# A change to a kernel

A Trainium2 kernel in raw Bass. Each change is traced through the code before it is run; then its result is given, and at the end why.

## The inputs

From the reference program:

~~~python
D_MODEL = 1024
BATCH = 1
SEQ = 512
DEPTH = 1
MEM_LEN = 256
RMS_EPS = 1e-6
RW_HEADS = 8
RW_HEAD_DIM = 64
RW_WIDTH = RW_HEADS * RW_HEAD_DIM
DECAY_LORA = 64
AAA_LORA = 64
LNX_EPS = 64e-5
L2_EPS = 1e-12
SW_HEADS = 8
SW_KV_HEADS = 2
SW_GROUP = SW_HEADS // SW_KV_HEADS
SW_HEAD_DIM = 64
SW_WIDTH = SW_HEADS * SW_HEAD_DIM
SW_KV_WIDTH = SW_KV_HEADS * SW_HEAD_DIM
WINDOW = 128
BLOCK = 128
ROPE_THETA = 10000.0
NEG_INF = -1e30
X_HEADS = 4
X_HEAD_DIM = 128
X_WIDTH = X_HEADS * X_HEAD_DIM
N_BRANCHES = 3
IN_SPLITS = (RW_WIDTH, RW_WIDTH, RW_WIDTH, DECAY_LORA, AAA_LORA, RW_WIDTH,
             SW_WIDTH, SW_KV_WIDTH, SW_KV_WIDTH, SW_WIDTH,
             X_WIDTH, X_WIDTH,
             N_BRANCHES * D_MODEL)
IN_WIDTH = sum(IN_SPLITS)
N_MEM = 256
A_HEADS = 8
HEAD_DIM = 64
A_WIDTH = A_HEADS * HEAD_DIM
IDX_HEADS = 4
IDX_DIM = 64
TOPK_MAX = 256
Q_BLOCK = 128
B_GROUPS = 8
B_WIDTH = D_MODEL - A_WIDTH
CONV_B_WIDTH = 31
MIX_WIDTH = A_WIDTH + B_WIDTH
D_FF = 2816
def setup_inputs(seed=0):
    out = dict(first_inputs(seed))
    for name, value in second_inputs(seed + 1).items():
        if name != "x":
            out[name + "_2"] = value
    return out
def setup_inputs(seed=0):
    import zlib
    import numpy as np
    out = dict(_drawn_inputs(seed))
    spreads = {}
    factors = {'mem_norm_g': 8.0,
     'w2': 3.443,
     'a0': 2.819,
     'k_k': 3.345,
     'lnx_g': 2.698,
     'lnx_b': 8.0,
     'q_norm_g': 8.0,
     'k_norm_g': 8.0,
     'sinks': 8.0,
     'xq_norm_g': 8.0,
     'xk_norm_g': 8.0,
     'norm_mix_g_2': 3.431,
     'conv_b_b_2': 3.574,
     'ln_b_g_2': 5.698,
     'ln_b_b_2': 7.142,
     'norm_cross_g_2': 8.0,
     'norm_mem_g_2': 8.0,
     'norm_ffn_g_2': 3.988,
     'ffn_conv_b_2': 6.032,
     'norm_final_g_2': 2.952}
    for name, (base, spread) in spreads.items():
        noise = np.random.default_rng([zlib.crc32(name.encode()), seed]).standard_normal(out[name].shape)
        drawn = base * np.exp(spread * noise) if base else spread * noise
        out[name] = __import__('jax').numpy.asarray(drawn.astype(out[name].dtype))
    for name, factor in factors.items():
        out[name] = (out[name] * factor).astype(out[name].dtype)
    return out
~~~

## The kernel

This version passes the check below. Parts that the changes do not touch are left out, as marked.

~~~python
import math
from contextlib import ExitStack
import numpy as np
import concourse.bass as bass
from concourse import mybir
P = 128
T = 512
NT = T // P
D = 1024
KD = D // P
M = 256
HD = 64
# ... lines 13 to 19 left out
PB = 8
MASKED = -1e30
# ... lines 22 to 26 left out
COLS = {}
# ... lines 28 to 34 left out
    COLS[_name] = (sum(n for _, n in COLS.values()), _n)
NCOLS = sum(n for _, n in COLS.values())
# ... lines 37 to 43 left out
def constants():
# ... lines 45 to 49 left out
    row, col = i[:, None], i[None, :]
# ... lines 51 to 85 left out
    after = np.where(col > row, MASKED, 0.0)
# ... lines 87 to 92 left out
        self.sem, self.n = sem, 0
    def inc(self, ins):
        ins.then_inc(self.sem, 1)
        self.n += 1
def build(nc, xt, memt, mem2t, weights, cols_d, cst_d, wa2_d, pos_d, pos2_d, out_d):
# ... lines 98 to 103 left out
    with ExitStack() as ctx:
# ... lines 105 to 112 left out
        cols = sb("cols", [P, NCOLS])
# ... lines 114 to 131 left out
        ya, yb, yc = take(4, T), take(4, T), take(4, T)
# ... lines 133 to 138 left out
        memq = mem.rearrange("p a b -> p (a b)").rearrange("p (a b) -> p a b", a=4)
# ... lines 140 to 142 left out
        skd, sv = take(2, T), take(NT, P)
        SP, PT = take(4, T), take(2, T)
# ... lines 145 to 173 left out
        mix = take(8, T)
        q2, qi, kd, kid = take(4, T), take(2, T), take(T), take(T)
        vwi = take(NT, 68)
# ... lines 177 to 221 left out
        def col(name, i=0, n=1, of=cols):
            o, m = COLS[name]
            assert i + n <= m
            return of[:, o + i:o + i + n]
        def con(name, i=0, n=P):
            o, m = CST[name]
            return cst[:, o + i * n:o + (i + 1) * n]
        def tok(t, n=P):
            return slice(t * n, (t + 1) * n)
# ... lines 231 to 236 left out
        v_done, v_read = signal("vbank_done"), signal("vbank_read")
        a_done, a_read = signal("abank_done"), signal("abank_read")
        o_done, o_read = signal("obank_done"), signal("obank_read")
# ... lines 240 to 248 left out
        bias_ready, exp_done, p_ready, pt_ready = (signal(n) for n in ("bias_ready", "exp_done", "p_ready", "pt_ready"))
# ... lines 250 to 263 left out
        operand_ready, sum_done, sum_read, qc_ready = (signal(n) for n in (
# ... lines 265 to 310 left out
        CROSSKV = [(who, n or KD) for who, n in stage_groups("cross kv", "conv norm")]
# ... lines 312 to 322 left out
        for first in (FRONT + 5 * KD, FRONT + 6 * KD, FRONT + 4 * KD, FRONT + 7 * KD, *range(GLU, GLU + 4 * KD, KD),
                      *range(FRONT, FRONT + 4 * KD, KD), *range(GLU + 4 * KD, GLU + 8 * KD, KD)):
# ... lines 325 to 335 left out
        CHUNKS = []
# ... lines 337 to 343 left out
        for first in (GLU - 64, OUT2 + 32, OUT2 + 32 + 64):
# ... lines 345 to 349 left out
        for p in range(NPANEL):
            ids = source[p * PB:(p + 1) * PB]
            parts = [0] + [b for b in range(1, PB) if ids[b] != ids[b - 1] + 1 or ids[b] % PB == 0] + [PB]
# ... lines 353 to 356 left out
        for g, (_, n) in enumerate(groups):
# ... lines 358 to 365 left out
        for m, (_, a, b, at) in enumerate(CHUNKS):
# ... lines 367 to 391 left out
            return bank[4:8] if n % 2 == 0 else bank[0:4]
        def halves_of(a):
            return a[:, 0:HT], a[:, HT:T]
# ... lines 395 to 412 stand in the diff
            for hd in range(4):
                for j in range(2):
                    score = [[(xq[:, hd, tok(2 * j + u_)], km[:, hd, :])] for u_ in range(2)]
                    pv = [(lambda o: o[:, 0:2 * P],
                           [(vm[:, s, tok(hd)], lambda pt, s=s: pt[:, 2 * s * P:2 * (s + 1) * P]) for s in range(2)])]
                    dst = yc[:, hd, tok(j, 2 * P)]
                    jobs.append((M, P ** -0.5, score, None, None, pv, lambda o: o[:, 0:2 * P], dst, dst))
            return jobs
        def sparse_jobs():
            jobs = []
# ... lines 423 to 438 stand in the diff
            for hd in range(4):
                for j in range(2):
                    score = [[(qc[:, 2 * hd + c, tok(2 * j + u_)], k2[:, 2 * hd + c, :]) for c in range(2)] for u_ in range(2)]
                    pv = [(lambda o, c=c: o[:, 2 * c * P:2 * (c + 1) * P],
                           [(v2[:, s, tok(2 * hd + c)], lambda pt, s=s: pt[:, 2 * s * P:2 * (s + 1) * P]) for s in range(2)])
                          for c in range(2)]
                    jobs.append((M, (2 * P) ** -0.5, score, None, None, pv,
# ... lines 446 to 454 stand in the diff
        SPLIT = 14
        POOL_TAPS = TAPS - 1 + SPLIT - 1
        def even_fills(i):
            return 1, 1, 1
        def sparse_fills(i):
            return (1, 1, 1) if i % 2 == 0 else (1, 0, 1)
        def issued(fills, i):
            return sum(sum(fills(k)) for k in range(i + 1))
        block = ctx.enter_context(nc.Block())
        @block.tensor
        def _(pe):
            mm = nc.tensor.matmul
            bufs = {"att": (SP, PT), "sq": kk, "lo": sq}
            def slot(i):
                return bufs["lo"][:, i, :] if i < 4 else bufs["sq"][:, i - 4, :]
# ... lines 470 to 545 left out
            def plain_set(name, n, at={}):
# ... lines 547 to 563 left out
                first = s == 0
# ... lines 565 to 643 left out
            def other_rows(last):
                pe_rows.inc(last)
                pe.wait_ge(pe_rows.sem, pe_rows.n)
            rings = {"v": (2, v_done, v_read), "a": (4, a_done, a_read), "o": (6, o_done, o_read)}
            def take_bank(kind):
                b0, done, read = rings[kind]
                n = state[kind]
                state[kind] += 1
                if n >= 2:
                    pe.wait_ge(read.sem, n - 1)
                return bank[b0 + n % 2]
            def take_pair(kind):
                _, _, read = rings[kind]
# ... lines 657 to 661 left out
            def norm_sums(ones, norms, tiles, n=T, first=0):
                for i in range(norms):
                    o = take_bank("a")
                    for c in range(tiles):
                        state["sq"] += 1
                        pe.wait_ge(sq_ready.sem, state["sq"])
                        s = slot(first + i * tiles + c)
                        last = mm(o[:, 0:n], ones, s[:, 0:n], start=c == 0, stop=c == tiles - 1)
                    a_done.inc(last)
            def norm_total():
                state["total"] += 1
                pe.wait_ge(total_ready.sem, state["total"])
                single("a", con("ones"), slot(0))
            def single(kind, lhsT, rhs, n=T):
# ... lines 676 to 697 stand in the diff
                        att["p"] += 1
                        pe.wait_ge(p_ready.sem, att["p"])
                        o = take_bank("a")
                        pbuf = bufs["att"][0][:, (att["p"] - 1) % 4]
                        for s in range(nk // P):
                            for u_ in range(U):
                                last = nc.tensor.transpose(o[:, (U * s + u_) * P:(U * s + u_ + 1) * P],
# ... lines 705 to 723 stand in the diff
                for n in range(2):
                    for c in range(KD):
                        if g == 0 and n == 0:
                            next_h()
                        last = mm(o[:, n * M:(n + 1) * M], weight(), memg[:, c, :], start=c == 0, stop=c == KD - 1)
# ... lines 729 to 735 left out
            single("a", con("ones"), mem_squares[:, 0, :], M)
            memory_keys(1)
            for n in range(4):
                for _ in dense_tokens_pairs(memg, 2, normed=n == 0):
# ... lines 740 to 742 left out
            work = plain_sets("front sets", 6)
            fill(work, 7 + 2)
            norm_sums(con("ones"), 2, 1, M)
# ... lines 746 to 748 left out
            norm_sums(con("ones"), 2, 1)
            fill(work)
            norm_sums(con("ones"), 2, 1, first=2)
            fill(work, 4 + 7 + 4)
            pe.wait_ge(cst_in.sem, 16)
            norm_sums(con("head_ones"), 2, 1)
            finish(work)
            work = stream([hs])
            fill(work, 3)
            norm_sums(con("head_ones"), 2, 1, first=2)
            finish(work)
            work = dense_tokens_pairs(h, NT)
            fill(work, 4)
            norm_sums(con("head_ones"), 1, 1, first=4)
            finish(work)
            dense(h)
            work = stream([hs] * 20)
            pe.wait_ge(norm_applied.sem, 2 + 4 + 4)
            def decay_sums(i):
                pe.wait_ge(lora_ready.sem, 1)
                single("a", wa2[0:64, tok(i)], lwa[0:64, :])
                single("a", wa2[64:128, tok(i)], lwa[64:128, :])
# ... lines 771 to 790 stand in the diff
            gates_from = state["o"]
            n_ml = n_xx = 0
            pe.wait_ge(head_done.sem, 4)
            for t in range(NT):
                for hb in range(2):
                    it = 2 * t + hb
                    heads = [(4 * hb + j, (4 * hb + j) // 2, 64 * (j % 2)) for j in range(4)]
                    def gram(o, slot_, lhs, rhs):
                        done = []
                        for j, (hd, i, p0) in enumerate(heads):
                            at = (2 * slot_ + j // 2) * P
                            done.append(mm(o[:, j % 2, at:at + P], lhs[p0:p0 + 64, i, tok(t)], rhs[p0:p0 + 64, i, tok(t)],
                                           start=True, stop=True))
                        return done[2:]
                    def chunk_gram(o, slot_, lhs, rhs):
                        done = []
                        for j, (hd, i, p0) in enumerate(heads):
                            at = (2 * slot_ + j // 2) * C
                            for c in range(2):
                                cols_ = tok(2 * t + c, C)
                                last = mm(o[64 * c:64 * c + 64, j % 2, at:at + C], lhs[p0:p0 + 64, i, cols_], rhs[p0:p0 + 64, i, cols_],
# ... lines 812 to 814 left out
                    def chunk_products(o, lhs, rhs, n=C):
                        for j in range(4):
                            for c in range(2):
                                rows = slice(64 * c, 64 * c + 64)
# ... lines 819 to 904 left out
                for c in range(2):
# ... lines 906 to 913 left out
                    for hd in range(8):
                        i, p0 = hd // 2, 64 * (hd % 2)
# ... lines 916 to 918 left out
                    if cc < 7:
                        o = take_bank("v")
                        for hd in range(8):
                            i, p0 = hd // 2, 64 * (hd % 2)
# ... lines 923 to 931 left out
            pe.wait_ge(v_read.sem, state["v"])
# ... lines 933 to 950 left out
            pe.wait_ge(v_read.sem, state["v"])
# ... lines 952 to 956 left out
            work = stream([hs] * 12)
# ... lines 958 to 965 left out
            for t in range(SEL):
                nk = (2 + t) * P
                for hd in range(4):
                    p0 = 64 * (hd % 2)
# ... lines 970 to 973 left out
            for i in range(4):
                single("v", con("rot2"), q2[:, i, :])
                fill(work)
            finish(work)
            pe.wait_ge(rope_done.sem, 6 + 8)
            pe.wait_ge(norm_applied.sem, NA + 1)
            def conv_mean():
# ... lines 981 to 983 left out
                for i in range(4):
                    last = mm(o[:, :], con("ones"), mix[:, 4 + i, :], start=i == 0, stop=i == 3)
                end_group(last)
            def conv_variance():
                o = dense_bank()
                for i in range(4):
                    pe.wait_ge(squares_ready.sem, i + 1)
                    last = mm(o[:, :], con("ones"), slot(i), start=i == 0, stop=i == 3)
                end_group(last)
            def cross_kv():
                for n in range(8):
                    yield from dense_pairs([mem2[:, c, :] for c in range(KD)], M)
# ... lines 996 to 1002 stand in the diff
            for j in range(6):
                for c in range(4):
                    last = mm(bank[2 + j][:, :], weight(), mix[:, c, :], start=c == 0, stop=False)
# ... lines 1006 to 1009 left out
            for j in range(6):
                for c in range(4):
                    last = mm(bank[2 + j][:, :], weight(), mix[:, 4 + c, :], start=False, stop=c == 3)
                end_group(last)
            for j in range(2):
                o = dense_bank()
                for c in range(KD):
                    last = mm(o[:, :], weight(), mix[:, c, :], start=c == 0, stop=c == KD - 1)
# ... lines 1018 to 1021 left out
            def square_sum():
                state["total"] += 1
                pe.wait_ge(total_ready.sem, state["total"])
                sum_done.inc(mm(bank[7][:, :], con("ones"), slot(0), start=True, stop=True))
# ... lines 1026 to 1032 stand in the diff
            def set_begin():
                g = state["group"]
                pe.wait_ge(dense_dve.sem, reads("dve", g - 2))
                if g == start["ffn pairs"] + 1:
                    pe.wait_ge(dense_act.sem, reads("act", g))
                a, b, c, d = set_banks(g - start["ffn pairs"])
                return (a[:, 0:HT], a[:, HT:T], d[:, 0:HT], d[:, HT:T], c[:, 0:HT], b[:, 0:HT], c[:, HT:T])
            pe.wait_ge(a_read.sem, state["a"])
            for n in range(2 * (HF - 1)):
                p1, p2, p3, p4, p5, p6, p7 = set_begin()
                w = [weight() for _ in range(2 * KD)]
                sums = wsum[:, n % 2]
                def product(o, lhs, rhs):
                    for c in range(4):
                        last = mm(o, lhs(c), rhs(c), start=c == 0, stop=c == 3)
                    return last
                def summed(i):
                    pe.wait_ge(wsum_ready.sem, 4 * (SETS + n) + i + 1)
                    return lambda c: sums[:, i, tok(c)]
# ... lines 1052 to 1104 left out
        def _(act):
            fn = nc.scalar.activation
            bufs = {"att": (SP, PT), "sq": kk, "lo": sq}
# ... lines 1108 to 1125 left out
            def norm_squares(srcs, n=T, scales=None, after=None, first=0, applied=None):
                act.wait_ge(norm_applied.sem, st["norm"] if applied is None else applied)
                for i, s in enumerate(srcs, first):
                    if after is not None:
                        act.wait_ge(dense_dve.sem, after + i + 1)
# ... lines 1131 to 1149 left out
            def silu_in(dst):
                o = dense_in()
                n = st["th"]
                if n >= 2:
                    act.wait_ge(silu_done.sem, n - 1)
                do(fn(dst, o[:, :], ACT.Copy, scale=0.5))
                do(fn(thz[:, n % 2], o[:, :], ACT.Tanh, scale=0.5), th_ready)
                dense_act_inc()
                st["th"] += 1
# ... lines 1159 to 1161 left out
            def copy_dense(dst, src, **kw):
                do(fn(dst, src, ACT.Copy, **kw), dense_act)
# ... lines 1164 to 1169 left out
            def gate():
                o = dense_in()
                n = st["gate"]
                st["gate"] += 1
                if n >= 2:
                    act.wait_ge(gate_used.sem, n - 1)
                do(fn(gt[n % 2], o[:, :], ACT.Tanh, scale=0.5), dense_act)
            def read_through(reading, stage_, pairs):
                while reading["done"] < through(stage_, pairs):
# ... lines 1179 to 1185 stand in the diff
                for i in range(n + 2):
                    read_through(reading, stage_, issued(fills, i - 2))
                    if i in before:
                        before[i]()
                    if i < n:
                        nk, scale, score, mask, sinks, *_ = jobs[i]
                        st["p"] += 1
                        act.wait_ge(bias_ready.sem, st["p"])
                        s = (st["p"] - 1) % 4
                        sbuf = bufs["att"][0][:, s]
                        raw_scores = sbuf
                        if mask is None:
                            act.wait_ge(v_done.sem, v_of[i] + 1)
                            raw_scores = bank[2 + v_of[i] % 2]
                        for u_ in range(len(score)):
                            if sinks is not None:
                                do(fn(small[:, s, 6 + u_:7 + u_], sinks[:, u_:u_ + 1], ACT.Exp, bias=small[:, s, 2 + u_:3 + u_], scale=1.0))
                            do(fn(sbuf[:, u_ * nk:(u_ + 1) * nk], raw_scores[:, u_ * nk:(u_ + 1) * nk], ACT.Exp,
                                  bias=small[:, s, 2 + u_:3 + u_], scale=scale, accum_out=small[:, s, 4 + u_:5 + u_]),
                               exp_done if u_ == len(score) - 1 else act_chain)
                    if i >= 2:
                        nk, _, score, *_ = jobs[i - 2]
# ... lines 1208 to 1214 stand in the diff
                        read_through(reading, stage_, issued(fills, i - 1) + fills(i)[0])
                read_through(reading, stage_, 4 * len(stage_))
            def a_read_inc():
                act.sem_inc(a_read.sem, 1)
                a_read.n += 1
            act.dma_start(cols[:, :], cols_d).then_inc(cols_in.sem, 16)
# ... lines 1221 to 1299 left out
            before = {KK_AT: kk_squares}
            for i in range(4):
                before[DECAY_AT[i] + 1] = lambda i=i: decay_tanh(i)
# ... lines 1303 to 1309 stand in the diff
            act.wait_ge(o_read.sem, 24)
            for t in range(NT):
                for hb in range(2):
                    it = 2 * t + hb
                    read_through(reading, GATED, GATE_PAIRS * it)
                    if hb == 0:
                        if t:
                            act.wait_ge(mn_ready.sem, 2 * t)
                        for dst in (bT, aT[:, :, 0:HD], kT, vT):
                            o = a_in()
                            src = o[:, :] if len(dst.shape) == 2 else o[:, :].rearrange("p (h d) -> p h d", h=8)
                            do(fn(dst, src, ACT.Copy), tm_ready)
# ... lines 1322 to 1349 left out
            def added_squares(first):
                act.wait_ge(norm_applied.sem, st["norm"])
                for i, tile in enumerate(PAIRED):
                    act.wait_ge(x_added.sem, first + i + 1)
# ... lines 1354 to 1406 left out
            for i in range(4):
                copy_dense(q2[:, i], dense_in()[:, :])
# ... lines 1409 to 1414 left out
            def conv_squares():
                for i in range(4):
                    act.wait_ge(conv_ready.sem, 3 + i + 1)
                    do(fn(slot(i), mix[:, 4 + i, :], ACT.Square), squares_ready)
# ... lines 1419 to 1422 left out
            def conv_tanh():
                for i in range(4):
                    act.wait_ge(conv_ready.sem, 3 + 4 + i + 1)
                    do(fn(tmp[:, i], mix[:, 4 + i, :], ACT.Tanh, bias=col("ln_b_b", i, of=half), scale=col("ln_b_g", i, of=half)), conv_th)
# ... lines 1427 to 1433 stand in the diff
            act.wait_ge(norm_applied.sem, st["norm"])
            nc.scalar.preload_act_table_set("natural_log_exp_and_others")
            norm_squares([x[:, i, :] for i in range(KD)], after=reads("dve", start["w_out_2"] - 1))
# ... lines 1437 to 1440 left out
            attention(cross_jobs())
# ... lines 1442 to 1448 left out
            def copy_p1(n):
                g = start["ffn pairs"] + n
# ... lines 1451 to 1474 left out
        def _(dve):
            V = nc.vector
            bufs = {"att": (SP, PT), "sq": kk, "lo": sq}
            def slot(i):
                return bufs["lo"][:, i, :] if i < 4 else bufs["sq"][:, i - 4, :]
            def mean_square(i):
                return bb[:, i, :] if i < 4 else kk[:, 1, :]
            st = {"dense": 0, "v": 0, "gate": 0, "o": 0, "rinv": 0, "square": 0, "used": 0, "tap": 0, "att": 0, "exp": 0}
            mine = [g for g, (w, _) in enumerate(groups) if w == "dve"]
# ... lines 1484 to 1486 left out
            def signal_now(sig):
                dve.sem_inc(sig.sem, 1)
                sig.n += 1
# ... lines 1490 to 1493 left out
            def ts1(out, a, s1, o0, sig=dve_chain):
                do(V.tensor_scalar(out, a, s1, None, o0), sig)
            def stt(out, a, s, b, o0, o1, sig=dve_chain):
# ... lines 1497 to 1505 stand in the diff
                dve.wait_ge(dense_done.sem, g + 1)
                st["dense"] += 1
                return bank[g % 2]
            def gated(j, more):
                g = mine[st["dense"]]
                n = st["gate"]
                st["gate"] += 1
# ... lines 1513 to 1515 left out
                signal_now(gate_used)
                if more:
                    tt(partial[j], partial[j], tmp[:, 2], ADD)
            def read_through(reading, stage_, pairs):
                while reading["done"] < through(stage_, pairs):
                    f = reading["todo"].pop(0)
                    if f is not None:
# ... lines 1523 to 1526 left out
            def add_square(i, last=KD - 1, of=None):
                st["square"] += 1
                dve.wait_ge(square_ready.sem, st["square"])
                if i:
                    to, part = (slot(0), slot(i)) if of is None else (of[:, 0, :], of[:, i, :])
# ... lines 1532 to 1582 left out
            def rope_query(i):
                q = memq[:, i, :]
                for u_ in range(2):
                    rotated_sine(tmp[:, 1], q, HD * u_, HD * u_)
                tt(tmp[:, 0], q, trig[:, 1], MUL)
                tt(q, tmp[:, 0], tmp[:, 1], ADD, rope_done)
            def rope_key(s):
                own = slice(HD * s, HD * s + HD)
                for u_ in range(2):
                    rotated_sine(tmp[:, 1], skn, HD * u_, HD * s)
                    tt(tmp[HD * u_:HD * u_ + HD, 0], skn[own, :], trig[own, 1], MUL)
                tt(skd[:, s, :], tmp[:, 0], tmp[:, 1], ADD, rope_done)
            def rope(dst, src):
                tt(tmp[:, 0], src, trig[:, 1], MUL)
                o = v_in()
                tt(tmp[:, 1], o[:, :], trig[:, 0], MUL, v_read)
                tt(dst, tmp[:, 0], tmp[:, 1], ADD, rope_done)
            def rope_keys():
                tt(tmp[:, 0], kraw, trig[:, 1], MUL)
                o = v_in()
                tt(tmp[:, 1], o[:, :], trig[:, 0], MUL, v_read)
# ... lines 1604 to 1610 stand in the diff
                    read_through(reading, stage_, issued(fills, i - 2))
                    if i < n:
# ... lines 1613 to 1619 stand in the diff
                        o3 = o[:, 0:w].rearrange("p (u n) -> p u n", u=U)
                        if mask is None:
                            do(V.reduce_max(mx, o3, AX))
                        else:
                            for u_ in range(U):
                                part = slice(u_ * nk, (u_ + 1) * nk)
                                do(V.tensor_tensor_reduce(bufs["att"][0][:, s, part], o[:, part], mask, 1.0, TAKEN, ADD, MAX,
                                                          mx[:, u_:u_ + 1]), v_read if u_ == U - 1 else dve_chain)
                        if sinks is None:
                            ts1(nb_, mx, -scale, MUL, bias_ready)
                        else:
                            stt(mx, mx, scale, sinks, MUL, MAX)
                            ts1(nb_, mx, -1.0, MUL, bias_ready)
                    if 1 <= i <= n:
                        nk, scale, score, mask, sinks, *_ = jobs[i - 1]
                        U = len(score)
                        s = st["exp"] % 4
                        st["exp"] += 1
                        dve.wait_ge(exp_done.sem, st["exp"])
                        if mask is None:
                            signal_now(v_read)
                        den = small[:, s, 4:4 + U]
                        if sinks is not None:
                            tt(den, den, small[:, s, 6:6 + U], ADD)
                        do(V.reciprocal(small[:, s, 8:8 + U], den))
# ... lines 1645 to 1654 stand in the diff
                        else:
                            tt(dst, o, gate, MUL, o_read)
                    if i in after:
                        after[i]()
                read_through(reading, stage_, 4 * len(stage_))
            dve.wait_ge(cols_in.sem, 16)
            ts1(half[:, :], cols[:, :], 0.5, MUL, halves)
# ... lines 1662 to 1706 left out
            def plain_take(name, n, dst):
# ... lines 1708 to 1711 left out
                def both(o):
# ... lines 1713 to 1751 left out
            for i in range(5):
                ri = rinv_refined(i)
                dst = memq[:, i, :] if i < 4 else skn
# ... lines 1755 to 1757 left out
            def shifted(n):
                dve.wait_ge(raw_ready.sem, n + 1)
                cur, prev = raw[:, n % 2, 1:T + 1], raw[:, n % 2, 0:T]
                dst, m = MIXED[n]
# ... lines 1762 to 1769 left out
            def decay_sums(i):
                assert {4 + i, i} <= set(mixed)
                dve.wait_ge(decay_th.sem, 2 * i + 1)
                half_decay = -0.5 * EXP_HALF
                ts(E[0], E[0], half_decay, half_decay, MUL, ADD)
                dve.wait_ge(cst_in.sem, 16)
                do(V.tensor_tensor_scan(E[1], con("restart", 0, T), E[0], 0.0, MUL, ADD))
                sums = E[1].rearrange("p (c t) -> p c t", t=C)
                tt(gexp[:, i, 0:7], sums[:, 0:7, C - 1], sums[:, 0:7, C // 2 - 1], SUB)
                tt(gexp[:, i, 0:7], gexp[:, i, 0:7], sums[:, 1:8, C // 2 - 1], ADD)
                tt(E[2].rearrange("p (c t) -> p c t", t=C), sums, sums[:, :, C // 2 - 1:C // 2].broadcast_to([P, T // C, C]), SUB)
                dve.wait_ge(decay_th.sem, 2 * i + 2)
                tt(E[3], E[2], E[0], SUB, decay_ready)
                ts(E[5], E[5], 0.5, 0.5, MUL, ADD)
                ts(tmp[:, 0], E[5], -1.0, col("k_a", i), ADD, MUL)
                stt(k[:, i, :], tmp[:, 0], 1.0, k[:, i, :], ADD, MUL)
                stt(E[0], r[:, i, :], col("r_k", i), k[:, i, :], MUL, MUL, rk_ready)
                tt(bb[:, i, :], kk[:, i, :], E[5], MUL)
            def decay_apply(i):
# ... lines 1789 to 1794 left out
                o = v_in()
                tt(bonus[:, i, :], o[:, :], v[:, i, :], MUL, v_read)
                signal_now(head_done)
            def first_decay():
                kk_apply()
                decay_sums(0)
            after = {}
            for i in range(4):
                after[1 + i] = lambda i=i: rope_query(i)
                after[DECAY_AT[i] + 1] = lambda i=i: decay_sums(i)
                after[DECAY_AT[i] + 2] = lambda i=i: decay_apply(i)
            for s in range(2):
                after[5 + s] = lambda s=s: rope_key(s)
            after[KK_AT + 1] = first_decay
            after[10] = lambda: dve.wait_ge(silu_done.sem, 8)
# ... lines 1810 to 1816 stand in the diff
                return a.unsqueeze(1).unsqueeze(1).broadcast_to(b22)
            def f4(a):
                return a.rearrange("p (j b t) -> p b j t", j=2, b=2)
            def product(o, slot_):
                return o[:, :, 2 * slot_ * P:2 * (slot_ + 1) * P].rearrange("p b (j t) -> p b j t", j=2)
            def v_pair():
                st["v"] += 2
                dve.wait_ge(v_done.sem, st["v"])
                return vpair
            def o_pair():
                st["o"] += 2
                dve.wait_ge(o_done.sem, st["o"])
                return opair
            incl = mask4(con("inclT"))
            def chunk4(name, i=0):
                return con(name, i, C).unsqueeze(1).unsqueeze(1).broadcast_to([P, 2, 2, C])
# ... lines 1833 to 1935 left out
            def fast_take(name, n):
# ... lines 1937 to 1939 left out
                def both(o):
# ... lines 1941 to 2046 left out
            def conv_centre():
                o = dense_in()
                for i in range(4):
                    stt(mix[:, 4 + i, :], o[:, :], -1.0 / 512, mix[:, 4 + i, :], MUL, ADD, conv_ready)
                signal_now(dense_dve)
            def conv_scale():
                ri = rinv_in(0)
                for i in range(4):
                    tt(mix[:, 4 + i, :], mix[:, 4 + i, :], ri, MUL, conv_ready)
            def conv_gate():
                for i in range(4):
                    dve.wait_ge(conv_th.sem, i + 1)
                    ts(mix[:, 4 + i, :], mix[:, 4 + i, :], col("ln_b_g", i, of=half), col("ln_b_b", i, of=half), MUL, ADD)
# ... lines 2060 to 2066 stand in the diff
            conv_gate()
            for j in range(KD):
                add_tile(j, 1.0, 6)
                ts1(h[:, j, :], x[:, j, :], col("norm_cross_g", j), MUL, h_ready)
# ... lines 2071 to 2078 left out
            for n in range(FAST):
                fast_take("cross q", n)
                for c in range(2):
                    tt(qc[:, n + 4 * c, :], tmp[:, c], ri, MUL, qc_ready)
                if n + 2 < FAST:
                    fast_weights("cross q", n + 2)
            signal_now(norm_applied)
            after = {i: (lambda i=i: fast_weights("cross o", i // 4, [i % 4])) for i in range(8)}
            after[5] = lambda: (fast_weights("cross o", 1, [1]), fast_operand(oc, 0, 2))
            after[7] = lambda: (fast_weights("cross o", 1, [3]), fast_operand(oc, 2, 2))
# ... lines 2089 to 2108 left out
            def pair_sums(n):
                if n >= 2:
                    dve.wait_ge(dense_done.sem, start["ffn pairs"] + n - 1)
# ... lines 2112 to 2114 left out
            def chunk_sums(m):
                j, k0, k1, at = CHUNKS[m]
# ... lines 2117 to 2120 left out
                elif m % 2 == 0:
                    dve.wait_ge(dense_done.sem, start["ffn pairs"] + 2 * (HF - 1) - 1 + m // 2)
# ... lines 2123 to 2126 left out
            def take_products(c11, c12_c21, c22):
# ... lines 2128 to 2131 left out
                def both(o):
# ... lines 2133 to 2182 left out
            dve.wait_ge(dense_act.sem, reads("act", start["ffn pairs"] - 1))
# ... lines 2184 to 2221 left out
        def _(pool):
# ... lines 2223 to 2226 left out
            dst = [y[:, n] for y in (yc, yb, ya) for n in range(4)]
# ... lines 2228 to 2264 left out
        def _(sp):
# ... lines 2266 to 2283 left out
def kernel(**inputs):
# ... lines 2285 to 2299 left out
    parts = [blocks(a["w_mem_kv"][0]), w_in[17:23], w_in[27:31], w_in[23:27], w_in[31:35]]
# ... lines 2301 to 2318 left out
    cols = np.zeros((P, NCOLS), np.float32)
# ... lines 2320 to 2359 left out
~~~

## The check

Each version is built for the chip and then run in the instruction-level simulator with its race detector on. The run must end, and the outputs must be finite and agree with the reference within bounds. A version can fail by a data race, a semaphore race, a deadlock, NaN or inf, wrong values, a read of memory that it has not written, or a refusal by the build. The simulator fills memory that was never written with NaN and refuses most reads of bytes that still belong to an earlier tile. The race detector takes semaphore waits and drains, with what follows from them, as order. Queue order serves between TensorE's matmuls and transposes, except in the row-tile case below; on another engine it does not order a compute instruction's write after an earlier compute instruction's read, whatever the distance. It also counts as data races, when nothing orders them, two engines on one PSUM bank and 32-partition quadrant, reads included; two matmuls from different row tiles of one tiling mode into one bank and quadrant; and two Pool instructions in which different Q7 cores both read or both write the same 16 partitions, the cores being counted from each operand's start partition. A wait on an engine's compute instruction covers its earlier compute instructions. Most reads of SBUF or PSUM bytes last written under another tensor's name are refused, padding included.

## Change 1, to the kernel above

~~~diff
--- before.py
+++ after.py
@@ -395,18 +395,20 @@
         def window_jobs():
             jobs = []
             for b in range(NT):
-                for pair in range(4):
-                    kv = pair // 2
-                    k0 = max(b - 1, 0) * P
-                    nk = (b + 1) * P - k0
-                    score = [[(memq[64 * u_:64 * u_ + 64, pair, tok(b)], skd[64 * u_:64 * u_ + 64, kv, k0:k0 + nk])]
-                             for u_ in range(2)]
-                    pv = [(lambda o, u_=u_: o[64 * u_:64 * u_ + 64, 0:P],
-                           [(sv[:, k0 // P + s, kv * HD:kv * HD + HD], lambda pt, s=s, u_=u_: pt[:, (2 * s + u_) * P:(2 * s + u_ + 1) * P])
-                            for s in range(nk // P)]) for u_ in range(2)]
-                    mask = con("causal", 1) if b == 0 else con("band", 0, 2 * P)
-                    jobs.append((nk, HD ** -0.5, score, mask, col("sinks", 2 * pair, 2), pv,
-                                 lambda o: o[:, 0:P], yb[:, pair, tok(b)], yb[:, pair, tok(b)]))
+                k0 = max(b - 1, 0) * P
+                nk = (b + 1) * P - k0
+                for kv in range(2):
+                    for u_ in range(2):
+                        rows, pairs = slice(64 * u_, 64 * u_ + 64), slice(2 * kv, 2 * kv + 2)
+                        score = [[(memq[rows, 2 * kv + i, tok(b)], skd[rows, kv, k0:k0 + nk])] for i in range(2)]
+                        pv = [(lambda o, rows=rows: o[rows, 0:2 * P],
+                               [(sv[:, k0 // P + s, kv * HD:kv * HD + HD], lambda pt, s=s: pt[:, 2 * s * P:2 * (s + 1) * P])
+                                for s in range(nk // P)])]
+                        mask = con("causal", 1) if b == 0 else con("band", 0, 2 * P)
+                        head = COLS["sinks"][0] + 4 * kv + u_
+                        jobs.append((nk, HD ** -0.5, score, mask, cols[:, head:head + 3:2], pv,
+                                     lambda o, rows=rows: o[rows, 0:2 * P].rearrange("p (i t) -> p i t", i=2),
+                                     yb[rows, pairs, tok(b)], yb[rows, pairs, tok(b)]))
             return jobs
         def memory_jobs():
             jobs = []
@@ -423,16 +425,16 @@
             for b in range(NT):
                 nk = (b + 1) * P
                 mask = con("causal", 1) if b == 0 else sel[:, b - 1, 0:nk]
-                for pair in range(4):
-                    for us in ([0, 1],) if b < 2 else ([0], [1]):
-                        score = [[(q2[64 * u_:64 * u_ + 64, pair, tok(b)], kd[64 * u_:64 * u_ + 64, 0:nk])] for u_ in us]
-                        n = len(us)
-                        pv = [(lambda o, u_=u_: o[64 * u_:64 * u_ + 64, 0:P],
-                               [(vwi[:, s, 0:HD], lambda pt, s=s, i=i, n=n: pt[:, (n * s + i) * P:(n * s + i + 1) * P])
-                                for s in range(nk // P)]) for i, u_ in enumerate(us)]
-                        lo, hi = 64 * us[0], 64 * us[-1] + 64
-                        jobs.append((nk, HD ** -0.5, score, mask, None, pv, lambda o, lo=lo, hi=hi: o[lo:hi, 0:P],
-                                     mix[lo:hi, pair, tok(b)], None))
+                n = 2 if b < 2 else 1
+                for p0 in range(0, 4, n):
+                    for u_ in range(2):
+                        rows, pairs = slice(64 * u_, 64 * u_ + 64), slice(p0, p0 + n)
+                        score = [[(q2[rows, p0 + i, tok(b)], kd[rows, 0:nk])] for i in range(n)]
+                        pv = [(lambda o, rows=rows, n=n: o[rows, 0:n * P],
+                               [(vwi[:, s, 0:HD], lambda pt, s=s, n=n: pt[:, n * s * P:n * (s + 1) * P]) for s in range(nk // P)])]
+                        jobs.append((nk, HD ** -0.5, score, mask, None, pv,
+                                     lambda o, rows=rows, n=n: o[rows, 0:n * P].rearrange("p (i t) -> p i t", i=n),
+                                     mix[rows, pairs, tok(b)], None))
             return jobs
         def cross_jobs():
             jobs = []
@@ -446,9 +448,19 @@
                                  lambda o: o[:, :].rearrange("p (c t) -> p c t", c=2),
                                  oc[:, 2 * hd:2 * hd + 2, tok(j, 2 * P)], None))
             return jobs
+        def paired_with(j, first):
+            return j >= first and (j - first) % 2 == 0
+        def scored_in(i, n, first):
+            return [j for j in (i,) if j < min(n, first)] + [j for j in (i, i + 1) if paired_with(i, first) and j < n]
+        def weighed_in(i, n, first):
+            return [j for j in (i - 3,) if 0 <= j < first and j < n] + [
+                j for j in (i - 4, i - 3) if paired_with(i - 4, first) and j < n]
+        def taken_in(i, n, first):
+            return [j for j in (i - 4,) if 0 <= j < first and j < n] + [
+                j for j in (i - 5, i - 4) if paired_with(i - 5, first) and j < n]
         v_of_jobs = []
         KK_AT = 13
-        DECAY_AT = (13, 16, 19, 22)
+        DECAY_AT = (13, 17, 19, 22)
         MIXED = [(lwa, 12)] + [(k[:, i, :], 4 + i) for i in range(4)] + [
             (dst[:, i, :], m + i) for i in range(4) for dst, m in ((r, 0), (v, 8))]
         GATE_PAIRS = 12
@@ -676,22 +688,41 @@
                 o = take_bank(kind)
                 rings[kind][1].inc(mm(o[:, 0:n], lhsT, rhs, start=True, stop=True))
             att = {"p": 0, "pt": 0}
-            def attention(jobs, work=iter(()), fills=even_fills, inject={}):
+            def attention(jobs, work=iter(()), fills=even_fills, inject={}, first=99):
                 n = len(jobs)
                 v_of = []
                 v_of_jobs.append(v_of)
-                for i in range(n + 3):
-                    if i < n:
-                        nk, _, score, *_ = jobs[i]
+                def scores(js):
+                    lists, lasts = [], []
+                    for j in js:
+                        nk, _, score, *_ = jobs[j]
                         v_of.append(state["v"])
                         o = take_bank("v")
-                        for u_, parts in enumerate(score):
-                            if u_ and parts[0][0].base_partition() != score[0][0][0].base_partition():
-                                other_rows(last)
-                            for c, (a, b) in enumerate(parts):
-                                last = mm(o[:, u_ * nk:(u_ + 1) * nk], a, b, start=c == 0, stop=c == len(parts) - 1)
+                        lists.append([(o[:, u_ * nk:(u_ + 1) * nk], a, b, c == 0, c == len(parts) - 1)
+                                      for u_, parts in enumerate(score) for c, (a, b) in enumerate(parts)])
+                    for both in zip(*lists):
+                        lasts = [mm(to, a, b, start=s, stop=e) for to, a, b, s, e in both]
+                    for last in lasts:
                         v_done.inc(last)
+                def weighed(js):
+                    lists, lasts = [], []
+                    for j in js:
+                        att["pt"] += 1
+                        pe.wait_ge(pt_ready.sem, att["pt"])
+                        o = take_bank("o")
+                        pt = bufs["att"][1][:, (att["pt"] - 1) % 2]
+                        lists.append([(view(o), vs, ps(pt), s == 0, s == len(parts) - 1)
+                                      for view, parts in jobs[j][5] for s, (vs, ps) in enumerate(parts)])
+                    for both in zip(*lists):
+                        lasts = [mm(to, a, b, start=s, stop=e) for to, a, b, s, e in both]
+                    for last in lasts:
+                        o_done.inc(last)
+                for i in range(n + 3):
+                    ready = weighed_in(i, n, first)
+                    scores(scored_in(i, n, first))
                     fill(work, fills(i)[0])
+                    if len(ready) == 2:
+                        weighed(ready)
                     if 2 <= i <= n + 1:
                         nk, _, score, *_ = jobs[i - 2]
                         U = len(score)
@@ -705,19 +736,11 @@
                                                            pbuf[:, u_ * nk + s * P:u_ * nk + (s + 1) * P], con("ident"))
                         a_done.inc(last)
                     fill(work, fills(i)[1])
-                    if i >= 3:
-                        pv = jobs[i - 3][5]
-                        att["pt"] += 1
-                        pe.wait_ge(pt_ready.sem, att["pt"])
-                        o = take_bank("o")
-                        pt = bufs["att"][1][:, (att["pt"] - 1) % 2]
-                        for view, parts in pv:
-                            for s, (vs, ps) in enumerate(parts):
-                                last = mm(view(o), vs, ps(pt), start=s == 0, stop=s == len(parts) - 1)
-                        o_done.inc(last)
+                    if len(ready) == 1:
+                        weighed(ready)
                     fill(work, fills(i)[2])
-                    if i in inject:
-                        inject[i]()
+                    for f in inject.get(i, ()):
+                        f()
             hs = [h[:, c, :] for c in range(KD)]
             def memory_keys(g):
                 o = dense_bank()
@@ -771,20 +794,21 @@
             def bonus_sum(i):
                 pe.wait_ge(rk_ready.sem, i + 1)
                 single("v", con("head_ones"), E[0])
-            inject = {}
+            inject = {i: [] for i in range(99)}
             for i in range(4):
-                inject[DECAY_AT[i]] = lambda i=i: decay_sums(i)
-                inject[DECAY_AT[i] + 2] = lambda i=i: bonus_sum(i)
+                inject[DECAY_AT[i] + 2].append(lambda i=i: bonus_sum(i))
+                if i:
+                    inject[DECAY_AT[i]].append(lambda i=i: decay_sums(i))
             def rotated():
                 pe.wait_ge(rope_done.sem, 6)
             def first_decay():
                 norm_sums(con("head_ones"), 4, 1)
                 decay_sums(0)
-            inject[7] = rotated
+            inject[7].append(rotated)
             assert KK_AT == DECAY_AT[0]
-            inject[KK_AT] = first_decay
+            inject[KK_AT].append(first_decay)
             pe.wait_ge(wa2_in.sem, 16)
-            attention(memory_jobs() + window_jobs(), work, inject=inject)
+            attention(memory_jobs() + window_jobs(), work, inject=inject, first=8)
             finish(work)
             ybs, ycs = ([y[:, c, :] for c in range(4)] for y in (yb, yc))
             work = stream([hs, ybs, hs, ycs] * len(GATES))
@@ -996,7 +1020,7 @@
                 for n in range(8):
                     yield from dense_tokens_pairs(mem2, 2)
             work = cross_kv()
-            attention(sparse_jobs(), work, sparse_fills, {26: conv_mean})
+            attention(sparse_jobs(), work, sparse_fills, {26: [conv_mean]}, first=0)
             pe.wait_ge(o_read.sem, state["o"])
             pe.wait_ge(v_read.sem, state["v"])
             pe.wait_ge(a_read.sem, state["a"])
@@ -1026,7 +1050,7 @@
             fast_stage("cross q", h, h_tiles, h_tiles, {0: square_sum})
             pe.wait_ge(dense_dve.sem, reads("dve", start["cross o"] - 2))
             pe.wait_ge(qc_ready.sem, 4)
-            attention(cross_jobs(), inject={1: lambda: pe.wait_ge(qc_ready.sem, 8)})
+            attention(cross_jobs(), inject={1: [lambda: pe.wait_ge(qc_ready.sem, 8)]})
             fast_stage("cross o", oc, lambda: pe.wait_ge(o_read.sem, state["o"] - 4), lambda: pe.wait_ge(o_read.sem, state["o"]))
             dense_scaled(PAIRED)
             dense(h)
@@ -1179,7 +1203,7 @@
                     if stage_[reading["done"]][0] == "act":
                         reading["todo"].pop(0)()
                     reading["done"] += 1
-            def attention(jobs, stage_=(), todo=(), fills=even_fills, before={}):
+            def attention(jobs, stage_=(), todo=(), fills=even_fills, before={}, first=99):
                 n = len(jobs)
                 v_of = v_of_jobs.pop(0)
                 reading = {"done": 0, "todo": list(todo)}
@@ -1208,7 +1232,7 @@
                         o = a_in()
                         st["pt"] += 1
                         if st["pt"] > 2:
-                            act.wait_ge(o_done.sem, st["pt"] - 2)
+                            act.wait_ge(o_done.sem, st["pt"] - 2 + (i >= 4 and paired_with(i - 4, first)))
                         w = len(score) * nk
                         do(fn(bufs["att"][1][:, (st["pt"] - 1) % 2, 0:w], o[:, 0:w], ACT.Copy), pt_ready)
                         a_read_inc()
@@ -1303,7 +1327,7 @@
                 before[DECAY_AT[i] + 2] = lambda i=i: decay_exps(i)
             attention(memory_jobs() + window_jobs(), FILL1,
                       [lambda n=n: silu_in(yb[:, n]) for n in range(4)] + [lambda n=n: raw_tile(n) for n in range(1, 13)] +
-                      [lambda n=n: silu_in(ya[:, n]) for n in range(4)], before=before)
+                      [lambda n=n: silu_in(ya[:, n]) for n in range(4)], before=before, first=8)
             act.wait_ge(head_done.sem, 4)
             act.wait_ge(silu_done.sem, 12)
             reading = {"done": 0, "todo": [gate] * (2 * len(GATES))}
@@ -1427,7 +1451,7 @@
             attention(sparse_jobs(), CROSSKV,
                       [lambda n=n: copy_dense(k2[:, n, :], dense_in()[:, 0:M]) for n in range(8)] +
                       [lambda n=n: copy_dense(v2[:, :, tok(n)], dense_in()[:, 0:M].rearrange("p (s d) -> p s d", s=2)) for n in range(8)],
-                      sparse_fills)
+                      sparse_fills, first=0)
             conv_squares()
             conv_rinv()
             conv_tanh()
@@ -1497,9 +1521,9 @@
                 do(V.scalar_tensor_tensor(out=out, in0=a, scalar=s, in1=b, op0=o0, op1=o1), sig)
             def copy(out, a, sig=dve_chain):
                 do(V.tensor_copy(out, a), sig)
-            def v_in():
+            def v_in(later=0):
                 st["v"] += 1
-                dve.wait_ge(v_done.sem, st["v"])
+                dve.wait_ge(v_done.sem, st["v"] + later)
                 return bank[2 + (st["v"] - 1) % 2]
             def dense_in():
                 g = mine[st["dense"]]
@@ -1604,7 +1628,7 @@
                 for dst, rows in ((kid, slice(64, 128)), (kd, slice(0, 64))):
                     for u_ in range(2):
                         tt(dst[64 * u_:64 * u_ + 64, :], tmp[rows, 0], tmp[rows, 1], ADD, rope_done if u_ else dve_chain)
-            def attention(jobs, stage_=(), todo=(), fills=even_fills, after={}):
+            def attention(jobs, stage_=(), todo=(), fills=even_fills, after={}, first=99):
                 n = len(jobs)
                 reading = {"done": 0, "todo": list(todo)}
                 for i in range(n + 4):
@@ -1613,7 +1637,7 @@
                         nk, scale, score, mask, sinks, *_ = jobs[i]
                         U = len(score)
                         w = U * nk
-                        o = v_in()
+                        o = v_in(paired_with(i, first))
                         s = st["att"] % 4
                         st["att"] += 1
                         mx, nb_ = small[:, s, 0:U], small[:, s, 2:2 + U]
@@ -1645,10 +1669,10 @@
                         for u_ in range(U):
                             pb = bufs["att"][0][:, s, u_ * nk:(u_ + 1) * nk]
                             ts1(pb, pb, small[:, s, 8 + u_:9 + u_], MUL, p_ready if u_ == U - 1 else dve_chain)
-                    if i >= 4:
-                        _, _, _, _, _, _, view, dst, gate = jobs[i - 4]
+                    for j in taken_in(i, n, first):
+                        _, _, _, _, _, _, view, dst, gate = jobs[j]
                         st["o"] += 1
-                        dve.wait_ge(o_done.sem, st["o"])
+                        dve.wait_ge(o_done.sem, st["o"] + paired_with(j, first))
                         o = view(bank[6 + (st["o"] - 1) % 2])
                         if gate is None:
                             copy(dst, o, o_read)
@@ -1810,7 +1834,7 @@
             shifted(0)
             dve.wait_ge(silu_done.sem, 4)
             attention(memory_jobs() + window_jobs(), FILL1, [None] * 4 + [lambda n=n: shifted(n) for n in range(1, 13)] + [None] * 4,
-                      after=after)
+                      after=after, first=8)
             reading = {"done": 0, "todo": gated_todo(GATES)}
             b22 = [P, 2, 2, P]
             def mask4(a):
@@ -2060,7 +2084,7 @@
                     stt(mix[:, 4 + i, :], tmp[:, i], 1.0, mix[:, 4 + i, :], ADD, MUL, mix_ready)
             after = {t: (lambda t=t: selected(t)) for t in range(SEL)}
             after.update({i: (lambda i=i: conv_taps(4 if i < 16 else 3)) for i in range(SEL, 25)})
-            attention(sparse_jobs(), CROSSKV, [None] * 16, sparse_fills, after)
+            attention(sparse_jobs(), CROSSKV, [None] * 16, sparse_fills, after, first=0)
             assert st["tap"] >= len(rest)
             conv_centre()
             conv_scale()
~~~

### Trace

Step 1. The diff in order.
- `window_jobs`: a job is now one `kv` and one row half `u_`, with two head pairs sharing rows. It touches `memq`, `skd`, `sv`, the sinks columns and `yb[rows, pairs, tok(b)]`.
- `sparse_jobs`: the same regrouping, with n = 2 for b < 2 and n = 1 after. It touches `q2`, `kd`, `vwi`, `mix`.
- New `paired_with`, `scored_in`, `weighed_in`, `taken_in` index helpers. `DECAY_AT[1]` goes from 16 to 17.
- PE `attention`: scores and PV products are issued for two jobs at once, interleaved, on "v" banks 2/3 and "o" banks 6/7. The `other_rows` wait is gone. `inject` values become lists.
- PE call sites: `first=8`, `first=0`, and the default 99 for cross.
- ACT `attention`: the `o_done` wait for a PT slot grows by one when `paired_with(i - 4, first)`.
- DVE: `v_in(later)`, the `o_done` wait plus `paired_with(j, first)`, and the `taken_in` loop.

Step 2. Window job contents. For kv=1, u_=0, `head` is the sinks base plus 4, and `cols[:, head:head+3:2]` takes offsets 4 and 6. Pairs 2 and 3 with u_=0 were 2·2+0=4 and 2·3+0=6, so the sinks agree. Score part i lands at `o[:, i*nk:...]`. The transpose puts part i of key block s at `(2*s + i)*P`, and the PV operand `pt[:, 2*s*P:2*(s+1)*P]` is both parts of block s. The view `"p (i t) -> p i t"` then writes pairs 2kv and 2kv+1. Two parts of nk = 256 fill one 512-column bank. Contents agree.

Step 3. Sparse job contents. With b < 2, n = 2 and width 2·256 = 512 at most. With b = 3, n = 1 and nk = 512, one bank. `n*s*P:n*(s+1)*P` matches the transpose layout for U = n. The order is u_=0 then u_=1 for the same p0, so each consecutive even/odd pair of jobs uses opposite row halves. The count is 2·4 + 2·8 = 24, even.

Step 4. Does removing `other_rows` leave two row tiles in one bank? Within a job all score operands now have the same `rows`. The two jobs of a pair take banks of opposite parity, since `take_bank` returns `bank[b0 + n % 2]` and consecutive n differ. A later use of a bank waits on `read.sem` of its previous use. The row tiles therefore meet only in different banks. For PV, the output partitions differ and K is 128 in both, again in two banks.

Step 5. Pairing indices with first = 8 and n = 8 + 16 = 24. `scored_in(7)` is [7]; `scored_in(8)` is [8, 9]; `scored_in(9)` is []; `scored_in(10)` is [10, 11]. `weighed_in(10)` is [7], `weighed_in(11)` is [], `weighed_in(12)` is [8, 9], and the last, i = 26, gives [22, 23]. `taken_in(11)` is [7], `taken_in(13)` is [8, 9], `taken_in(27)` is [22, 23]. Every job appears once on each list.

Step 6. The v ring at the boundary from memory jobs to window jobs. In `scores`, the loop `for j in js:` calls `o = take_bank("v")` for each job first, and matmuls are issued only afterwards, in `for both in zip(*lists)`. `take_bank` does `if n >= 2: pe.wait_ge(read.sem, n - 1)`. Let B be the v count before the attention.
- PE slot 8, job 8: n = B+8, waits for `v_read` ≥ B+7, meaning jobs 0 to 6 read.
- PE slot 8, job 9: n = B+9, waits for `v_read` ≥ B+8, meaning job 7 read.
Both waits stand in the PE queue ahead of any matmul of jobs 8 and 9.

When does DVE release job 7's bank? Job 7 is a memory job; its tuple `(M, P ** -0.5, score, None, None, pv, ...)` has mask None. For such a job, `do(V.reduce_max(mx, o3, AX))` gives no `v_read`. The release comes in the block `if 1 <= i <= n:` with `jobs[i - 1]`: `dve.wait_ge(exp_done.sem, st["exp"])`, then `if mask is None: signal_now(v_read)`. For job 7 that is DVE iteration i = 8.

In the same iteration, earlier in program order, stands `if i < n:` for job 8 with `o = v_in(paired_with(i, first))`. `paired_with(8, 8)` is true, so `dve.wait_ge(v_done.sem, st["v"] + later)` asks for B+9+1 = B+10, both job 8 and job 9.

So PE holds at `v_read` ≥ B+8 before the matmuls that raise `v_done` to B+9 and B+10, while DVE holds at `v_done` ≥ B+10 before the `signal_now` that raises `v_read` to B+8. Each waits for the other.

Step 7. Can anything else raise `v_read` to B+8? In slots 0 to 7 the only injection is `rotated` at 7, which waits on `rope_done` and takes no v bank. `bonus_sum` takes "v" at slots 15, 19, 21 and 24, all later. ACT, which reads the scores of job 7, raises `exp_done` only; the printed lines let DVE alone release the bank. Even without the `later` term DVE would need `v_done` B+9 for job 8, and that matmul stands behind the same PE wait. Before the change job 9's bank was taken in PE slot 9, after job 8's matmuls were issued, so DVE could pass. The cycle does not depend on timing.

Step 8. Is the masked steady state sound? At slot 10, job 11 needs job 9 read. DVE iteration 9 reads a masked job and signals `v_read` in its own `tensor_tensor_reduce`, ahead of iteration 10's wait. No cycle there. In the sparse stage every mask is `con("causal", 1)` or `sel[...]`, so first = 0 has no unmasked predecessor either. The cross stage keeps first = 99 and single jobs.

Step 9. The o ring and PT slots. At slot 12, jobs 8 and 9 need `o_read` of jobs 6 and 7, given in DVE iterations 10 and 11. Their `pt_ready` comes from ACT iterations 10 and 11. At i = 12 ACT copies job 10 into the PT slot of job 8 and waits for `o_done` 9 and 8 together; PE issues `weighed(ready)` before the transpose of job 10, so this order holds.

Step 10. `bonus_sum` order against pairs. Slots 15, 19 and 21 are odd, so both jobs of the pair precede the bonus on PE, and DVE takes job 15 before `decay_apply` in `after[15]`. With 16 the bonus at slot 18 would have followed both 18 and 19 on PE but job 18 alone on DVE, which explains the move to 17. Slot 24 has no scores. This part closes.

Step 11. Weighing. Operands, banks, PT slots and decay order hold up. The boundary between jobs 7 and 8 does not: PE asks for job 7's bank before giving job 8's scores, and DVE frees job 7's bank only after it has job 8's scores. That is met on every schedule, in the first attention stage, so the forecast is a deadlock. No earlier race or wrong value is seen in the printed lines.

Verdict before the run: it deadlocks (chance of passing: 4 in 100).

### Result

The version deadlocked.

~~~text
DeadlockException: Deadlock detected!
simulate(): machine quiescent with 35 timeline(s) still parked — deadlock:
  core 0 I-13646: parked on SemWait { wait: SyncWait { sync_type: semaphore, id: 142, ant_name: Some("th_ready"), wait_mode: sem_ge_imm, wait_value: Some(9), wait_reg: None }, receive_overhead_ns: 35 }
  core 0 I-14011: parked on SemWait { wait: SyncWait { sync_type: semaphore, id: 116, ant_name: Some("dense_done"), wait_mode: sem_ge_imm, wait_value: Some(22), wait_reg: None }, receive_overhead_ns: 0 }
  core 0 I-643: parked on SemWait { wait: SyncWait { sync_type: semaphore, id: 120, ant_name: Some("vbank_read"), wait_mode: sem_ge_imm, wait_value: Some(8), wait_reg: None }, receive_overhead_ns: 29 }
[cut]
~~~

## Trying a fix

Step 6 found it: the `vbank_read` wait for 8 is PE's for job 9, with B = 0, and the withheld increment is job 7's. DVE must release that bank before its wait for both jobs' `v_done`. Only this boundary has an unmasked job before a pair.

~~~diff
--- before.py
+++ after.py
@@ -1638,4 +1638,7 @@
                         U = len(score)
                         w = U * nk
+                        if i and paired_with(i, first) and jobs[i - 1][3] is None:
+                            dve.wait_ge(exp_done.sem, st["exp"] + 1)
+                            signal_now(v_read)
                         o = v_in(paired_with(i, first))
                         s = st["att"] % 4
@@ -1661,5 +1664,5 @@
                         st["exp"] += 1
                         dve.wait_ge(exp_done.sem, st["exp"])
-                        if mask is None:
+                        if mask is None and not paired_with(i, first):
                             signal_now(v_read)
                         den = small[:, s, 4:4 + U]
~~~

ACT's exponentials of job 7 need only its own `bias_ready` and scores, so DVE can free the bank at the start of iteration 8, and PE then issues jobs 8 and 9. The release still follows the last read, and each job signals once. Recounting the bonus banks and the o ring shows no second cycle. The risk is a fault in paired windows or sparse jobs that the early deadlock hid, above all in left-out lines. Chance of passing: 80 in 100.

The patched version passed the check.

The run confirms that the cycle is gone; the patched version was not run on a chip. The patch cures the fault and keeps the pairs. DVE's maxima of job 8 now follow ACT's exponentials of job 7, an overlap given up. "need only" is false: what ACT queued in earlier iterations, its `read_through(reading, stage_, issued(fills, i - 1) + fills(i)[0])` reads among it, stands before them too. B = 0 and the engine of the printed wait rest on left-out lines. Neither hunk was tested alone.

## Why change 1 failed

The rule comes from the code: two in-order queues with crossed semaphore waits cannot advance, whatever the timing, when nothing else raises either semaphore. A chip would hang too.

The same late release stood in the passing kernel. There PE took one bank per slot, so job 8 needed only job 6's read, given in DVE iteration 7.

The trace in hindsight. The forecast was right. Step 6 decided it; it left the base B open, and the printed value fits B = 0. Recounted without a fault: the `scored_in`, `weighed_in` and `taken_in` lists, the 24 sparse jobs, `bonus_sum` at slots 15, 19, 21 and 24, and the o-ring waits. Step 7 said "the printed lines let DVE alone release the bank"; the patch, which only moves that DVE signal earlier and puts a second wait for the same exponentials before it, bears this out. The patched version settles steps 8 to 10 for the checker: it keeps the paired order, the PT wait and `DECAY_AT`.

To carry over. When a producer begins to take two ring buffers before issuing either job, check at every pair, the first included, whether the consumer frees the buffers that the pair needs before it waits for either job of the pair. Look above all where the preceding jobs free theirs an iteration late.
